# A change to a kernel

A Trainium2 kernel in Tile. Each change is traced through the code before it is run; then its result is given, and at the end why.

## The inputs

From the reference program:

~~~python
D_MODEL = 1024
BATCH = 1
SEQ = 256
DEPTH = 1
DEC_BATCH = 1
DEC_SEQ = 2048
PAST_LEN = 512
GRID_W = 64
N_HEADS = 4
HEAD_DIM = 64
V_DIM = 2 * HEAD_DIM
ATTN_WIDTH = N_HEADS * V_DIM
QK_WIDTH = N_HEADS * 2 * HEAD_DIM
N_FOUR_GROUPS = 4
FOUR_GROUP = 128
FOUR_WIDTH = N_FOUR_GROUPS * FOUR_GROUP
PROJ_WIDTH = 2 * QK_WIDTH + ATTN_WIDTH + FOUR_WIDTH
MIX_WIDTH = ATTN_WIDTH + FOUR_WIDTH
D_FF = 4 * D_MODEL
ROPE_BASE = 10000.0
ROPE_AXIS_DIM = HEAD_DIM // 2
Q_BLOCK = 128
EPS = 1e-6
kernel_name = "hybrid_diffattn_fnet_prefix_dit_step"
_drawn_inputs = setup_inputs
def setup_inputs(seed: int = 0) -> dict:
    key = jax.random.key(seed)
    ks = jax.random.split(key, 24)
    f32 = jnp.float32
    nrm = lambda k, shape, s: (jax.random.normal(k, shape, f32) * s)
    return {
        'x_prompt': nrm(ks[0], (BATCH, SEQ, D_MODEL), 1.0),
        'x_sample': nrm(ks[1], (DEC_BATCH, DEC_SEQ, D_MODEL), 1.0),
        'c': nrm(ks[2], (DEC_BATCH, D_MODEL), 1.0),
        'cache_k': nrm(ks[3], (DEC_BATCH, DEPTH, PAST_LEN, N_HEADS, 2, HEAD_DIM), 1.0),
        'cache_v': nrm(ks[4], (DEC_BATCH, DEPTH, PAST_LEN, N_HEADS, V_DIM), 1.0),
        'c_ctx': nrm(ks[5], (D_MODEL,), 1.0),
        'w_mod': nrm(ks[6], (DEPTH, D_MODEL, 6 * D_MODEL), 0.5 * D_MODEL ** -0.5),
        'b_mod': nrm(ks[7], (DEPTH, 6 * D_MODEL), 0.02),
        'norm1_g': 1.0 + nrm(ks[8], (DEPTH, D_MODEL), 0.02),
        'w_in': nrm(ks[9], (DEPTH, D_MODEL, PROJ_WIDTH), D_MODEL ** -0.5),
        'q_norm_g': 1.0 + nrm(ks[10], (DEPTH, HEAD_DIM), 0.02),
        'k_norm_g': 1.0 + nrm(ks[11], (DEPTH, HEAD_DIM), 0.02),
        'lambda_q1': nrm(ks[12], (DEPTH, HEAD_DIM), 0.1),
        'lambda_k1': nrm(ks[13], (DEPTH, HEAD_DIM), 0.1),
        'lambda_q2': nrm(ks[14], (DEPTH, HEAD_DIM), 0.1),
        'lambda_k2': nrm(ks[15], (DEPTH, HEAD_DIM), 0.1),
        'subln_g': 1.0 + nrm(ks[16], (DEPTH, V_DIM), 0.02),
        'w_four': nrm(ks[17], (DEPTH, N_FOUR_GROUPS, FOUR_GROUP, FOUR_GROUP), FOUR_GROUP ** -0.5),
        'w_out': nrm(ks[18], (DEPTH, MIX_WIDTH, D_MODEL), MIX_WIDTH ** -0.5),
        'norm2_g': 1.0 + nrm(ks[19], (DEPTH, D_MODEL), 0.02),
        'w1': nrm(ks[20], (DEPTH, D_MODEL, D_FF), D_MODEL ** -0.5),
        'w2': nrm(ks[21], (DEPTH, D_FF, D_MODEL), D_FF ** -0.5),
    }
def setup_inputs(seed=0):
    import zlib
    import numpy as np
    out = dict(_drawn_inputs(seed))
    spreads = {}
    factors = {'cache_k': 4.783,
     'cache_v': 4.024,
     'norm1_g': 3.117,
     'q_norm_g': 8.0,
     'k_norm_g': 2.759,
     'lambda_q1': 8.0,
     'lambda_k1': 3.667,
     'lambda_q2': 64.0,
     'lambda_k2': 8.0,
     'subln_g': 23.943,
     'norm2_g': 6.17}
    for name, (base, spread) in spreads.items():
        noise = np.random.default_rng([zlib.crc32(name.encode()), seed]).standard_normal(out[name].shape)
        drawn = base * np.exp(spread * noise) if base else spread * noise
        out[name] = __import__('jax').numpy.asarray(drawn.astype(out[name].dtype))
    for name, factor in factors.items():
        out[name] = (out[name] * factor).astype(out[name].dtype)
    return out
~~~

## The kernel

This version passes the check below. Parts that the changes do not touch are left out, as marked.

~~~python
import functools
import math
from contextlib import ExitStack
import numpy as np
import concourse.bass as bass
import concourse.tile as tile
from concourse import mybir
from concourse.masks import make_identity
F32 = mybir.dt.float32
F32R = mybir.dt.float32r
AF = mybir.ActivationFunctionType
ALU = mybir.AluOpType
# ... lines 13 to 15 left out
P = 128
D = 1024
KD = D // P
NP = 256
NS = 2048
NT = NP + NS
PAST = 512
H = 4
# ... lines 24 to 27 left out
TSTEP, AVS = 5.2, 6
FULL = (4, 14)
PSCALE = 512 / math.sqrt(256 * 128)
def f32(ap):
    return ap.bitcast(F32)
def body(tc, a, out):
    nc = tc.nc
    ctx = ExitStack()
    with ctx:
        const = ctx.enter_context(tc.tile_pool(name="const", bufs=1))
        dram = ctx.enter_context(tc.tile_pool(name="dram", bufs=1, space=DRAM))
        def cst(name, shape, dt=F32):
            return const.tile(shape, dt, tag=name, name=name)
        def scratch(name, shape):
            return dram.tile(shape, F32, tag=name, name=name)
        fp, fs = scratch("fp", [NP, 512]), scratch("fs", [NS // 2, 512])
        fsum, fdif, frev = (scratch(x, [NS // 2, 512]) for x in ("fsum", "fdif", "frev"))
        vs = scratch("vs", [NS, 512])
        NK = (PAST + NS, NP)
# ... lines 47 to 53 stand in the diff
        gates = [scratch(f"gate{n}", [2, D]) for n in range(2)]
        hop = [[scratch(f"hd{p}_{b}", [P, 4, 384]) for b in range(3)] for p in range(8)]
        tsum = [scratch(f"tsum{k}", [P, 3, 512]) for k in range(16)]
        sop = [[scratch(f"sd{p}_{b}", [P, 16, 384]) for b in range(3)] for p in range(8)]
        ident = cst("ident", [P, P])
        make_identity(nc, ident)
        mhalf = cst("mhalf", [P, 16])
        nc.vector.memset(mhalf, -0.5)
        ones = cst("ones", [P, 1])
        nc.vector.memset(ones, 1.0)
        modc = cst("modc", [P, 48, 2])
        scale1 = cst("scale1", [P, KD, 2])
        scale2 = cst("scale2", [P, KD, 2])
        cols = cst("cols", [P, P])
# ... lines 68 to 74 left out
        def mm3(ps, lh, ll, rh, rl, first, last):
            nc.tensor.matmul(ps, lh, rh, start=first, stop=False)
            nc.tensor.matmul(ps, lh, rl, start=False, stop=False)
            nc.tensor.matmul(ps, ll, rh, start=False, stop=last)
# ... lines 79 to 88 left out
        def setup_cond(pool, pps, rows):
            e = pool.tile([16, P], F32, tag="t2", name="e", bufs=6)
            nc.scalar.activation(e, rows[0:16, :], AF.Exp, scale=-1.0)
# ... lines 92 to 95 left out
            nc.tensor.transpose(pr, rows, ident)
            nc.vector.tensor_copy(cols, pr)
            nc.vector.tensor_scalar_mul(cols[:, 96:97], cols[:, 96:97], 1.0 - LAM_INIT)
        GN = []
        def load_gains(pool):
            shift(pool, 64, "p")
            GN.extend(pool.tile([P, P], F32, tag=f"{x}g", name=f"{x}g", bufs=1) for x in "qk")
            qg, kg = GN
            for t, n in ((qg, "q_norm_g"), (kg, "k_norm_g")):
                nc.gpsimd.dma_start(t[:, 0:64], a[n].partition_broadcast(P).rearrange("p o d -> p (o d)"))
            lq = pool.tile([P, 512], F32, tag="ff", name="lq", bufs=4)[:, 0:256].rearrange("p (n d) -> p n d", d=64)
            for i, n in enumerate(("lambda_q1", "lambda_q2", "lambda_k1", "lambda_k2")):
                nc.gpsimd.dma_start(lq[:, i, :], a[n].partition_broadcast(P).rearrange("p o d -> p (o d)"))
# ... lines 109 to 128 left out
        def mod_bias(gi, pm):
            b = cols[:, 32 + gi * 4:32 + gi * 4 + 4].unsqueeze(2).to_broadcast([P, 4, 2])
            nc.vector.tensor_add(modc[:, gi * 4:gi * 4 + 4, :], pm, b)
        def mod_group(t2, pps, gi, w):
            pr = pps.tile([P, 512], F32, tag="pg", name=f"pr{gi}")
            for k in range(KD):
                nc.tensor.matmul(pr[0:2, :], cols[:, k:k + 9:8], w[k // 2][:, k % 2, :], start=(k == 0), stop=(k == KD - 1))
            r = t2(f"mr{gi}")
            nc.scalar.copy(r[0:2, :], pr[0:2, :])
            pm = pps.tile([P, 4, 2], F32, tag="pm", name=f"pm{gi}")
            for j in range(4):
                nc.tensor.transpose(pm[:, j, :], r[0:2, j * P:(j + 1) * P], ident[0:2, 0:2])
            mod_bias(gi, pm)
        def mod_group_v(t2, sums, gi, w):
            for s in range(2):
                acc = t2(f"macc{gi}_{s}")
                for k in range(KD):
                    wk, sc = w[k // 2][:, k % 2, :], cols[:, 8 * s + k:8 * s + k + 1]
                    if k == 0:
                        nc.vector.tensor_scalar_mul(acc, wk, sc)
                    else:
                        nc.vector.scalar_tensor_tensor(acc, wk, sc, acc, op0=ALU.mult, op1=ALU.add)
                nc.vector.tensor_reduce(sums[:, gi % 4, s, :], acc.rearrange("p (c i) -> p c i", i=32), axis=AX.X, op=ALU.add,
                                        apply_transpose=True)
        FIN = {}
        def quads(t2, nm):
            z = t2(nm)[:, 0:224]
            nc.gpsimd.memset(z, 0.0)
            nc.gpsimd.tensor_add(z[:, 96:128], ident[:, 0:32], ident[:, 32:64])
            for q in (2, 3):
                nc.gpsimd.tensor_add(z[:, 96:128], z[:, 96:128], ident[:, 32 * q:32 * q + 32])
            return z
        def mod_sums(t2, pps, sums, gi):
            z = quads(t2, f"quad{gi}")
            FIN[gi] = pm = pps.tile([P, 4, 2, 4], F32, tag="pm", name=f"pm{gi}")
            for q in range(4):
                nc.tensor.matmul(pm, z[:, 96 - 32 * q:224 - 32 * q], sums[:, :, :, q::4], start=(q == 0), stop=(q == 3))
        def mod_finish(gi):
            nc.vector.tensor_add(modc[:, gi * 4:gi * 4 + 16, :].rearrange("p (g j) s -> p g j s", j=4),
                                 FIN.pop(gi).rearrange("p g s j -> p g j s"),
                                 cols[:, 32 + gi * 4:48 + gi * 4].rearrange("p (g j) -> p g j", j=4).unsqueeze(3).to_broadcast([P, 4, 4, 2]))
        def gate_store(t2, pps, n):
            c0 = (16, 40)[n]
            pr = pps.tile([P, 512], F32, tag="pg", name=f"pgate{n}")
            gr = t2(f"gr{n}")
            nc.tensor.transpose(pr[0:16, 0:P], modc[:, c0:c0 + 8, :].rearrange("p k s -> p (k s)"), ident)
            nc.scalar.copy(gr[0:16, 0:P], pr[0:16, 0:P])
            for s in range(2):
                nc.scalar.dma_start(gates[n][s].rearrange("(k p) -> k p", p=P), gr[s:16:2, 0:P])
        def gate_load(dst, n, s):
            nc.sync.dma_start(dst, gates[n][s:s + 1, :].partition_broadcast(P).rearrange("p o d -> p (o d)"))
        def mk_scale(dst, c0, gcol):
            nc.vector.tensor_scalar_add(dst, modc[:, c0:c0 + KD, :], 1.0)
            nc.vector.tensor_mul(dst, dst, cols[:, gcol:gcol + KD].unsqueeze(2).to_broadcast([P, KD, 2]))
        NRS = []
        def norm_sq(pool, xt, nm):
            junk = pool.tile([P, D], mybir.dt.bfloat16, tag="nsq", name=f"nsq{nm}", bufs=1)
            ss = pool.tile([P, 1], F32, tag="nss", name=f"nss{nm}")
            nc.scalar.activation(junk, xt, AF.Square, accum_out=ss)
            nc.vector.tensor_scalar(ss, ss, 1.0 / D, EPS, op0=ALU.mult, op1=ALU.add)
            rs = pool.tile([P, 1], F32, tag="nrs", name=f"nrs{nm}")
            pow_mhalf(rs, ss, 1)
            NRS.append(rs)
        def norm_scale(xt, dst=None):
            nc.vector.tensor_scalar_mul(xt if dst is None else dst, xt, NRS.pop())
        def norm(pool, xt, nm, dst=None):
            norm_sq(pool, xt, nm)
            norm_scale(xt, dst)
        def mod_T(pool, pps, xn, scale, shift0, s, nm, bufs=1):
            hT = pool.tile([P, KD, P], F32, tag="hT", name=f"hT{nm}", bufs=bufs)
            for b in range(2):
                pt = pps.tile([P, 4, P], F32, tag="pt", name=f"pt{nm}_{b}")
                for j in range(4):
                    k = b * 4 + j
                    nc.tensor.transpose(pt[:, j, :], xn[:, k * P:(k + 1) * P], ident)
                for j in range(4):
                    k = b * 4 + j
                    nc.scalar.activation(hT[:, k, :], pt[:, j, :], AF.Identity,
                                         bias=modc[:, shift0 + k, s:s + 1], scale=scale[:, k, s:s + 1])
            return hT
        right = ExitStack()
        with ExitStack() as c1:
            p1 = c1.enter_context(tc.tile_pool(name="p1", bufs=2))
            wp = c1.enter_context(tc.tile_pool(name="p1w", bufs=1))
            pp = c1.enter_context(tc.tile_pool(name="p1p", bufs=2, space=PSUM))
            pps = c1.enter_context(tc.tile_pool(name="p0p", bufs=1, space=PSUM))
            N1 = NT // P
# ... lines 216 to 218 left out
            def t2r(nm):
                return po.tile([P, 512], F32R, tag="t2r", name=nm, bufs=6)
            X, HH, PJ, RS, QK = {}, {}, {}, {}, {}
            def load(i):
                X[i] = p1.tile([P, D], F32, tag="x", name=f"x{i}")
# ... lines 224 to 233 left out
            def proj(i, g):
                ps = pp.tile([P, 512], F32, tag="pj", name=f"pj{i}_{g}", bufs=4)
                hh, hl = HH[i]
                for k in range(KD):
                    mm3(ps, hh[:, k, :], hl[:, k, :], wh[g][k], wl[g][k], k == 0, k == KD - 1)
                PJ[i, g] = ps
            def squares(i, m):
                if m == 0:
                    RS[i] = (p1.tile([P, 16], F32, tag="qss", name=f"qss{i}"), p1.tile([P, 16], F32, tag="qrs", name=f"qrs{i}"))
                ss, rs = RS[i]
                sq = t2(f"sq{i}_{m}")
                nc.scalar.activation(sq, PJ[i, m], AF.Square)
                nc.vector.tensor_reduce(ss[:, m * 8:m * 8 + 8], sq.rearrange("p (g d) -> p g d", d=64), axis=AX.X, op=ALU.add)
                c = slice(m * 8, m * 8 + 8)
                nc.vector.tensor_scalar(ss[:, c], ss[:, c], 1.0 / 64, EPS, op0=ALU.mult, op1=ALU.add)
                nc.gpsimd.tensor_tensor(rs[:, c], ss[:, c], mhalf[:, c], op=ALU.pow)
# ... lines 250 to 293 left out
            def head_T(src, nm):
                pt = pp.tile([P, 4, P], F32, tag="pt", name=f"pt{nm}")
# ... lines 296 to 383 left out
            with tc.manual_schedule():
                with tc.tile_pool(name="p0r", bufs=3) as rows, tc.tile_pool(name="p0m", bufs=KD - 3, side="right") as more:
                    rw = load_cond(p1)
                    wm = []
                    for k in range(KD):
                        wm.append((rows if k < 3 else more).tile([P, 2048], F32, tag="row", name=f"wm{k}"))
# ... lines 390 to 395 left out
                    pt0 = [pp.tile([P, 4, P], F32, tag="pt", name=f"pta0_{b}") for b in range(2)]
# ... lines 397 to 415 left out
                W = {(g, x): [(wp if g == 2 else wr).tile([P, 512], F32R, tag=f"w{x}{g}_{k}", name=f"w{x}{g}_{k}") for k in range(KD)]
                     for g in (1, 0, 3, 2) for x in "hl"}
                wh, wl = ([W[g, x] for g in range(4)] for x in "hl")
                with tc.tile_pool(name="p0h", bufs=6, reuse_waits="tile") as halves:
                    wraw = []
                    def w_half(n):
                        k, h = divmod(n, 2)
                        wraw.append(halves.tile([P, 1024], F32, tag="half", name=f"win{k}_{h}"))
# ... lines 424 to 436 left out
                    pm = pps.tile([P, 10, 2], F32, tag="pg", name="pm10")
                    pq = pps.tile([P, 2, 6], F32, tag="pm", name="pm6")
# ... lines 439 to 496 left out
                            pt1[b] = pp.tile([P, 4, P], F32, tag="pt", name=f"pta1_{b}")
# ... lines 498 to 501 left out
                po = c1.enter_context(tc.tile_pool(name="p1o", bufs=2, reuse_waits="tile"))
# ... lines 503 to 550 left out
            V = nc.vector
# ... lines 552 to 633 left out
        with ExitStack() as c2:
# ... lines 635 to 638 left out
            pp = c2.enter_context(tc.tile_pool(name="f_p", bufs=2, space=PSUM, reuse_waits="tile"))
            ys = [yp.tile([P, NS], F32, tag=f"ys{g}", name=f"ys{g}") for g in range(4)]
            cw = []
            def yT(dst, g, A, B, w, mirror_dst, parity=False):
# ... lines 643 to 653 left out
                def go():
# ... lines 655 to 660 left out
                    V = nc.gpsimd if g == 3 else nc.vector
# ... lines 662 to 723 left out
            REV = {}
            def reverse(n, t):
                d, T = DD[n], n // P // 2
# ... lines 727 to 730 left out
            def even_odd(n, t):
                if (n, t) not in REV:
                    reverse(n, t)
                d, T, ps = DD[n], n // P // 2, REV.pop((n, t))
# ... lines 735 to 762 left out
            with tc.manual_schedule():
# ... lines 764 to 779 left out
                def group_parts(h):
                    r = fw.tile([P, 2, 2, P], F32, tag=f"cw{h}", name=f"cw{h}")
                    nc.scalar.copy(r, pws[h].rearrange("p (g t c) -> p g t c", g=2, t=2))
                    cw.extend(r[:, j] for j in range(2))
                A = [None] * 4
# ... lines 785 to 798 left out
                for g in range(4):
# ... lines 800 to 802 left out
                    B = evac(pa, 1, 512, f"o{g}_1")
# ... lines 804 to 812 left out
                for n, (ea, ma, eb, mb), w, p in (
# ... lines 814 to 817 left out
                    for g in range(4):
                        if n in "pl":
                            nA, nB = (ab_half(g, q, (PR, S3)[n == "l"], MT[m][0], n) for q, m in enumerate((ma, mb)))
# ... lines 821 to 835 left out
        WOUT, LASTO, MIX0 = [], [], []
        c3o = ExitStack()
        with ExitStack() as c3_:
            aks = [kv_even.enter_context(tc.tile_pool(name="a_ke", bufs=1, side="right", reuse_waits="tile")),
                   c3_.enter_context(tc.tile_pool(name="a_ko", bufs=1, side="right", reuse_waits="tile"))]
            at = c3_.enter_context(tc.tile_pool(name="a_t", bufs=2, reuse_waits="tile"))
# ... lines 842 to 845 left out
            pS = c3_.enter_context(tc.tile_pool(name="a_ps", bufs=5, space=PSUM, reuse_waits="tile"))
            PCUT = 1024
            @functools.cache
            def PRO():
                return pPO.tile([P, 512], F32, tag="po", name="po")
            class Head:
                def __init__(self, s, h):
# ... lines 853 to 856 left out
                    self.tok0 = (NP, 0)[s] // P
                    self.hc = slice(h * P, h * P + P)
                def load_k(self):
                    ak = self.ak = kp if self.s else aks[self.h % 2]
                    self.KS = []
                    for m in range(2):
                        t = ak.tile([P, self.nk], F32R, tag=f"KS{m}_{self.s}", name=f"KS{m}{self.nm}")
                        nc.sync.dma_start(f32(t), kd[self.s][self.h, m])
                        self.KS.append(t)
                def load_v(self):
                    s, h, ak = self.s, self.h, self.ak
                    self.V = ak.tile([P, self.nkt, 2, P], F32R, tag=f"V_{s}", name=f"V{self.nm}")
                    nc.sync.dma_start(f32(self.V), vd[s][h])
                    self.vf = {}
                    if not s:
                        for kb in FULL:
                            t = ak.tile([P, 2, P], F32, tag=f"vf{kb}", name=f"vf{kb}{self.nm}")
                            r = (kb - 4) * P
                            nc.sync.dma_start(t, vs[r:r + 2 * P, self.hc].rearrange("(t p) e -> p t e", p=P))
# ... lines 876 to 878 left out
            class Group:
                def __init__(self, hd, g):
                    self.hd, self.g, self.nm = hd, g, f"{hd.nm}_{g}"
                    self.S, self.mx, self.sm, self.p0, self.p1, self.tot = {}, {}, {}, {}, {}, {}
                    self.pt, self.A = {}, {}
                    self.po, self.half = None, []
                    self.nmul = 0
                    self.edge = 20 * g - 1 if hd.h == hd.s == 0 and g < 2 else None
                    self.last = hd.h == H - 1 and g == NS // 256 - 1
                    self.drain = hd.h == H - 1 and g == NS // 256 - 2
                def qload(self):
                    self.Q = at.tile([P, 2, 2, 256], F32R, tag="Q", name=f"Q{self.nm}", bufs=3)
                    nc.sync.dma_start(f32(self.Q), qd[self.hd.s][self.hd.h, self.g])
                    if self.nm == "s0_0":
                        shift(at, 128, "a")
                    self.op = aks[0] if self.last else at
                    self.s0e = self.op.tile([P, 2], F32, tag="s0e", name=f"s0e{self.nm}", bufs=1 if self.last else 6)
                def bank(self, nm, tag):
                    if self.edge is not None:
                        self.edge += 1
                        n = self.edge % (7 if self.last or self.drain else 8)
                        if n == 7:
                            return PRO()
                        tag = "pt" if n > 4 else "S"
                    if self.g == 1 and self.edge == 32:
                        self.edge = None
                    return (pS if tag == "S" else pT).tile([P, 512], F32, tag=tag, name=nm)
                def fill(self, j, m, b):
# ... lines 907 to 911 left out
                    w = min(512, self.hd.nk - b * 512)
                    S = self.bank(f"S{self.nm}_{j}_{m}_{b}", "S")
                    for x in range(2):
                        nc.tensor.matmul(S[:, :w], self.Q[:, x, m, j * P:j * P + P], self.hd.KS[m][:, b * 512:b * 512 + w],
# ... lines 916 to 919 left out
                def comb(self, j, m):
                    nc.vector.tensor_reduce(self.mx[j][:, m, 6:7], self.mx[j][:, m, 0:self.hd.nbk], axis=AX.X, op=ALU.max, negate=True)
                def exp(self, j, m, b):
                    nk, nm = self.hd.nk, f"{self.nm}_{j}"
# ... lines 924 to 930 left out
                    else:
                        x = int(c0 >= PCUT)
                        if (j, x) not in self.p1:
                            self.p1[j, x] = at.tile([P, min(nk, (PCUT, 2560 - PCUT)[x])], F32, tag=f"P1{x}_{self.hd.s}", name=f"P1{nm}_{x}")
                        dst = self.p1[j, x][:, c0 - x * PCUT:c0 - x * PCUT + w]
                    nc.scalar.activation(dst, S, AF.Exp, bias=self.mx[j][:, m, 6:7], accum_out=self.sm[j][:, m, b:b + 1])
                def combine(self, j):
                    nk, tot = self.hd.nk, self.tot[j]
                    nc.vector.tensor_reduce(tot[:, 0:2], self.sm[j][:, :, 0:self.hd.nbk], axis=AX.X, op=ALU.add)
                    nc.vector.reciprocal(tot[:, 2:3], tot[:, 1:2])
                    nc.gpsimd.tensor_scalar(tot[:, 3:4], tot[:, 0:1], tot[:, 2:3], nlam, op0=ALU.mult, op1=ALU.mult)
                    nc.gpsimd.tensor_scalar(self.s0e[:, j:j + 1], tot[:, 0:1], tot[:, 0:1], EPS, op0=ALU.mult, op1=ALU.mult)
                    for x in range(2):
                        lo, hi = (512 if j and self.last else 0, PCUT)[x], min(nk, (PCUT, 2560)[x])
# ... lines 945 to 948 left out
                        nc.gpsimd.tensor_scalar(p, p, tot[:, 3:4], 0.0, op0=ALU.mult, op1=ALU.add)
                        nc.gpsimd.tensor_add(d, d, p)
                def combine_v(self, j):
                    d = self.p0[j][:, 0:512]
                    nc.vector.scalar_tensor_tensor(d, self.p1[j, 0][:, 0:512], self.tot[j][:, 3:4], d, op0=ALU.mult, op1=ALU.add)
                def tr(self, kb):
                    if not kb:
                        self.edge = -1 if self.last else None
                    if self.drain and kb == 10:
                        self.edge = -1
                    pt = self.bank(f"pt{self.nm}_{kb}", "pt")
                    for t in range(2):
                        for j in range(2):
                            c = (t * 2 + j) * P
                            nc.tensor.transpose(pt[:, c:c + P], self.p0[j][:, (kb + t) * P:(kb + t + 1) * P], ident)
                    self.pt[kb] = pt
                def ah(self, kb):
                    full = kb in self.hd.vf
                    t = at.tile([P, 512], F32 if full else F32R, tag="af" if full else "ah", name=f"ah{self.nm}_{kb}", bufs=2 if full else 4)
                    (nc.vector.tensor_copy if self.drain and kb == FULL[0] else nc.scalar.copy)(t, self.pt[kb])
                    self.A[kb] = [t]
                def al(self, kb):
                    t = at.tile([P, 512], F32R, tag="al", name=f"al{self.nm}_{kb}", bufs=4)
                    nc.vector.tensor_sub(t, self.pt[kb], f32(self.A[kb][0]))
                    self.A[kb].append(t)
                def mul(self, kb):
                    if self.po is None:
                        self.po = PRO()
                    A = self.A.pop(kb)
                    for t in range(2):
                        c = slice(t * 256, t * 256 + 256)
                        first = self.nmul == 0
                        self.nmul += 1
                        last = self.nmul == self.hd.nkt
                        if len(A) == 1:
                            x = P if kb in self.half and not t else 0
                            nc.tensor.matmul(self.po[:, x:256], self.hd.vf[kb][:, t, :], A[0][:, t * 256 + x:t * 256 + 256], start=first, stop=last)
                        else:
                            mm3(self.po[:, 0:256], self.hd.V[:, kb + t, 0, :], self.hd.V[:, kb + t, 1, :], A[0][:, c], A[1][:, c], first, last)
                def mul_part(self, kb):
                    self.half.append(kb)
                    nc.tensor.matmul(self.po[:, 0:P], self.hd.vf[kb][:, 0, :], self.A[kb][0][:, 0:P], start=False, stop=False)
# ... lines 991 to 1015 stand in the diff
                    self.tl = [at.tile([P, 10], F32, tag="tlp", name=f"tl{self.nm}_{j}") for j in range(2)]
                def scores(self, j, m):
                    for x in range(2):
                        nc.tensor.matmul(PRO()[:, 256:512], self.Q[:, x, m, j * P:j * P + P], self.hd.KS[m],
                                         start=False, stop=(x == 1), skip_group_check=True)
                def rowmax(self, j, m):
                    nc.vector.tensor_reduce(self.tl[j][:, m:m + 1], PRO()[:, 256:512], axis=AX.X, op=ALU.max, negate=True)
                def exp(self, j, m):
                    d = at.tile([P, 256], F32, tag=f"P{m}_1", name=f"P{m}{self.nm}_{j}", bufs=2 - m)
                    (self.p1 if m else self.p0)[j] = d
                    nc.scalar.activation(d, PRO()[:, 256:512], AF.Exp, bias=self.tl[j][:, m:m + 1], accum_out=self.tl[j][:, 2 + m:3 + m])
                def combine(self, j):
                    t, p = self.tl[j], self.p1[j]
                    nc.vector.reciprocal(t[:, 4:5], t[:, 3:4])
                    nc.gpsimd.tensor_scalar(t[:, 5:6], t[:, 2:3], t[:, 4:5], nlam, op0=ALU.mult, op1=ALU.mult)
                    nc.gpsimd.tensor_scalar(self.s0e[:, j:j + 1], t[:, 2:3], t[:, 2:3], EPS, op0=ALU.mult, op1=ALU.mult)
                    nc.gpsimd.tensor_scalar(p, p, t[:, 5:6], 0.0, op0=ALU.mult, op1=ALU.add)
                    nc.gpsimd.tensor_add(self.p0[j], self.p0[j], p)
                def ah(self):
                    t = at.tile([P, 512], F32R, tag="ahp", name=f"ah{self.nm}", bufs=1)
                    nc.scalar.copy(t, self.pt[0])
                    self.A[0] = [t]
                def al(self):
# ... lines 1039 to 1055 stand in the diff
            T = TSTEP
            u = T / 5.0
            def load_wout():
                ak = aks[0]
                wv = a["w_out"][0].rearrange("(k p) n -> p k n", p=P)
                ts = [ak.tile([P, NK[0]], F32R, tag=f"KS{m}_0", name=f"wout{m}") for m in range(2)]
                ts.append(ak.tile([P, NK[0] // P, 2, P], F32R, tag="V_0", name="wout2").rearrange("p t x e -> p (t x e)"))
                for n, k in ((0, 0), (0, 1), (1, 2), (1, 3), (2, 4), (2, 5), (2, 6), (2, 7)):
# ... lines 1064 to 1079 stand in the diff
                add(base - 18 * T + 0.7 if h else -3.04 * T, hd.load_k)
                add(base - 14 * T + 0.7 if h else 0.9 * T, hd.load_v)
                add(base + 2 * T + 0.7, hp.load_k)
                add(base + 2 * T + 0.71, hp.load_v)
                gp = Prompt(hp, 0)
                G = [base + (AVS + 4 * g) * T for g in range(8)]
                add(G[1] - 3 * T, gp.qload)
                for j in range(2):
                    for m in range(2):
# ... lines 1089 to 1097 stand in the diff
                    for st in range(4):
                        j, m = divmod(st, 2)
                        t0 = base + st * T
                        for b in range(hd.nbk):
                            add(t0 - T + (0.76 + 0.66 * b) * u, gr.fill, j, m, b)
                            add(t0 - T + (1.26 + 0.66 * b) * u, gr.rowmax, j, m, b)
                            add(t0 + 0.66 * b * u, gr.exp, j, m, b)
                        add(t0 - 0.45 * u, gr.comb, j, m)
                        if m:
                            add(t0 + (4.5 if gr.last and j else 5.9) * u, gr.combine, j)
                            if gr.last and j:
                                add(t0 + T + 5.3 * u, gr.combine_v, j)
                    kbs = list(range(0, hd.nkt, 2))
                    for q in range(4):
                        w = base + (AVS + q) * T
                        if q % 2 == 0:
                            order = [kbs.pop(0) for _ in range(2)]
                            tr_t, ah_t, al_t = [0.7, 2.2], [3.3, 3.8], [4.6, 5.2]
                        else:
                            order = [kbs.pop(0) for _ in range(3)]
                            tr_t, ah_t, al_t = [0.7, 2.2, 3.86], [3.3, 3.8, 4.4], [None, 4.6, 5.2]
                        for n, kb in enumerate(order):
                            add(w + tr_t[n] * u, gr.tr, kb)
                            add(w + (2.0 if gr.drain and kb == FULL[0] else ah_t[n]) * u, gr.ah, kb)
                            if al_t[n]:
                                add(w + al_t[n] * u, gr.al, kb)
                            add(w + T + (3.9 + 0.01 * n) * u, gr.mul, kb)
# ... lines 1125 to 1140 stand in the diff
        ORDER = (1, 6, 2, 7, 5, 4, 3)
        NF = DFF // P // 2
        w1s = a["w1"][0].rearrange("(k p) f -> p k f", p=P)
        RAW, HR = {}, {}
        def bf(q):
            b, f = divmod(q, NF)
            return b, (NF - 1 - f if b % 2 else f)
        def raw(nm, src):
            t = ms1.tile([P, 512], F32, tag="raw", name=nm, bufs=8)
            nc.sync.dma_start(t.rearrange("p (k f) -> p k f", f=src.shape[-1]) if len(src.shape) == 3 else t, src)
            return t
        def w_load(q):
            RAW[q] = {}
# ... lines 1154 to 1168 left out
        def op(nm, shared=True):
# ... lines 1170 to 1172 left out
        def t_load(n):
            p, k = PO[n // 16], n % 16
            TR[n] = []
            for rc in {1: (11,), 2: (21,), 3: (22,), 5: (0,), 7: (1,), 6: (2,), 4: (2, 21)}[p]:
                r, c = divmod(rc, 10)
                src = w2s[:, r - 1, k, (c - 1) * 512:c * 512] if r else tsum[k][:, c]
                TR[n].append(raw(f"b{rc}_{n}", src))
        def t_prep(n):
# ... lines 1181 to 1183 left out
            hi, lo = op(f"T{n}", n % (16 + AHEAD) < OPB)
            nc.scalar.copy(hi, src)
# ... lines 1186 to 1191 left out
        def s_prep(m):
# ... lines 1193 to 1195 left out
            nc.scalar.copy(hi, src)
# ... lines 1197 to 1204 left out
        ITEMS.append((NQ - 1, 3))
# ... lines 1206 to 1209 left out
        def w_cast(n):
            if n < len(ITEMS):
                q, p = wset(ITEMS[n][0]), ITEMS[n][1]
                if (q, p) not in WO5:
                    WO5[q, p] = op(f"W{q}_{p}")
                    nc.scalar.copy(WO5[q, p][0], RAW[q][LEFT[p]])
                    LO.append((q, p))
# ... lines 1217 to 1221 left out
        def h_halves(b, p, x):
            HR[b, p] = []
            for n in range(2):
                t = ms2s.tile([P, 2, 384], F32R, tag=f"s{x}", name=f"hs{b}_{p}_{n}", bufs=2)
                nc.sync.dma_start(f32(t), hop[p][b][:, 2 * n:2 * n + 2, :])
                HR[b, p].append((slice(2 * n, 2 * n + 2), f32(t)))
# ... lines 1228 to 1230 left out
        def h_parts(b, p):
# ... lines 1232 to 1238 left out
            src = src if isinstance(src, list) else [(slice(0, 4), src)]
            def high():
                for c, t in src:
                    nc.scalar.copy(hi[:, c, :], t)
# ... lines 1243 to 1273 left out
        NTH = NT // P // 2
# ... lines 1275 to 1277 left out
        with c3o, ExitStack() as c4, ExitStack() as c4x, ExitStack() as c4w:
            tm = c4.enter_context(tc.tile_pool(name="o_m", bufs=2, reuse_waits="tile"))
            wl1 = c4.enter_context(tc.tile_pool(name="o_wl", bufs=1, reuse_waits="tile"))
            t4 = c4.enter_context(tc.tile_pool(name="o_t", bufs=2, reuse_waits="tile"))
            shift(t4, 128, "o")
            wh1 = c4.enter_context(tc.tile_pool(name="o_wh", bufs=1, reuse_waits="tile"))
            tg = c4.enter_context(tc.tile_pool(name="o_g", bufs=2, reuse_waits="tile"))
            tx = c4x.enter_context(tc.tile_pool(name="o_x", bufs=2, reuse_waits="tile"))
            wp0 = c4w.enter_context(tc.tile_pool(name="o_w0", bufs=1, reuse_waits="tile"))
            pp = c4.enter_context(tc.tile_pool(name="o_p", bufs=2, space=PSUM, reuse_waits="tile"))
            g1 = [tg.tile([P, D], F32, tag=f"g1_{s}", name=f"g1_{s}", bufs=1) for s in range(2)]
            WO = [[[q.tile([P, 512], F32R, tag=f"wo{x}{hf}_{k}", name=f"wo{x}{hf}_{k}") for k in range(KD)] for x, q in zip("hl", qs)]
                  for hf, qs in ((0, (wp0, wp0)), (1, (wh1, wl1)))]
            M, XT, XN, HT, PS = {}, {}, {}, {}, {}
            def w_split(hf, k0=0, k1=KD):
# ... lines 1293 to 1300 stand in the diff
                    XT[i] = [f32(ms2s.tile([P, 2, 384], F32R, tag="sh", name=f"xo{i}_{hf}", bufs=2)).rearrange("p a b -> p (a b)")[:, 0:512]
                             for hf in range(2)]
                    for hf in range(2):
                        nc.sync.dma_start(XT[i][hf], src[:, hf * 512:hf * 512 + 512])
                else:
# ... lines 1306 to 1325 stand in the diff
                nc.vector.tensor_sub(ml, mT, f32(mh))
                M[i] = [[t[:, k, :] for k in range(KD)] for t in (mh, ml)]
            def x_half(i, hf):
                return XT[i][hf] if i == LAST else XT[i][:, hf * 512:hf * 512 + 512]
            def out_mm(i, hf, k0=0, k1=KD):
                mh, ml = M[i]
                if not k0:
                    PS[i, hf] = pp.tile([P, 512], F32, tag="po", name=f"po4_{i}_{hf}", bufs=3)
                po = PS[i, hf]
                wh, wl = WO[hf]
                for k in range(k0, k1):
                    mm3(po, mh[k], ml[k], wh[k], wl[k], k == 0, k == KD - 1)
            def out_post(i, hf):
                s = 1 if i < 2 else 0
# ... lines 1340 to 1348 left out
            def x_norm(i):
                XN[i] = tg.tile([P, D], F32, tag="xn", name=f"xn{i}")
                norm(t4, XT[i], f"b{i}", XN[i])
            def finish(i):
# ... lines 1353 to 1355 left out
                b, c = t // 3, slice(t % 3 * P, t % 3 * P + P)
# ... lines 1357 to 1363 left out
                T = [t4.tile([P, 4, P], F32, tag="ht", name=f"ht{n}_{t}", bufs=6) for n in range(4)]
                nc.gpsimd.tensor_sub(T[0], b12, b11)
                nc.gpsimd.tensor_sub(T[1], b22, T[0])
                nc.gpsimd.tensor_sub(T[2], b22, b12)
                nc.gpsimd.tensor_sub(T[3], T[1], b21)
                for p, src in ((1, b11), (6, T[1]), (2, b21), (7, T[2]), (5, T[0]), (4, T[3]), (3, b22)):
                    nc.sync.dma_start(hop[p][b][:, :, c], src)
            with tc.manual_schedule():
                N4 = len(seq)
                s0, s1, s2 = seq[:3]
                mix_load(s1)
                x_load(s0)
# ... lines 1376 to 1379 left out
                mix(s0)
                w_split(1, 1, 4)
                out_mm(s0, 1, 0, 2)
                for fn in LASTO[:2]:
                    fn()
                w_split(1, 4)
                out_mm(s0, 1, 2, 4)
                for fn in LASTO[2:]:
                    fn()
                mix(s1)
                out_mm(s0, 1, 4)
# ... lines 1391 to 1397 left out
                out_post(s0, 1)
                out_mm(s0, 0)
                out_post(s1, 1)
                mix(s2)
                out_post(s0, 0)
                x_store(s0)
                x_norm(s0)
# ... lines 1405 to 1410 left out
                finish(s0)
                for n, i in enumerate(seq[2:], 2):
# ... lines 1413 to 1444 left out
        with c5r, ExitStack() as c5:
            hp.update((p, c5.enter_context(tc.tile_pool(name=f"m_h{p}", bufs=1, reuse_waits="tile"))) for p in (3, 4, 5, 7, 2))
            shift(hp[3], 64, "h")
            t5 = c5.enter_context(tc.tile_pool(name="m_t", bufs=2, reuse_waits="tile"))
            pp = c5.enter_context(tc.tile_pool(name="m_p", bufs=2, space=PSUM, reuse_waits="tile"))
            PSB, U, G = {}, {}, {}
# ... lines 1451 to 1458 left out
            def ts_load(k):
                TS[k] = ms1.tile([P, 4, 384], F32, tag="hr", name=f"ts{k}", bufs=3).rearrange("p a b -> p (a b)").rearrange("p (n c) -> p n c", n=3)
# ... lines 1461 to 1467 left out
            def mms(q, p):
                b = q // NF
                bank = {1: "A", 2: "A", 6: "B", 7: "B", 5: "C", 3: "C", 4: "D"}[p]
                first = p in (1, 6, 5, 4)
                if first:
                    PSB[q, bank] = pp.tile([P, 384], F32, tag=f"p{bank}", name=f"p{bank}{q}")
                ps = PSB[q, bank]
                (wh, wl), (hh, hl) = WO5[wset(q), p], HO[b, p]
                for k in range(4):
                    c = slice(k * P, k * P + P)
                    nc.tensor.matmul(ps, wh[:, c], hh[:, k, :], start=first and k == 0, stop=False, skip_group_check=True)
                    nc.tensor.matmul(ps, wh[:, c], hl[:, k, :], start=False, stop=False, skip_group_check=True)
                    nc.tensor.matmul(ps, wl[:, c], hh[:, k, :], start=False, stop=k == 3, skip_group_check=True)
                return ps
            SQ = []
            def squares():
                for q, nm, z in SQ:
                    g = t5.tile([P, 384], F32, tag=f"g{nm}", name=f"g{nm}_{q}")
                    nc.scalar.activation(g, z, AF.Relu)
                    nc.scalar.activation(g, g, AF.Square)
                    G[q, nm] = g
                SQ.clear()
            def post(q, p, ps):
# ... lines 1491 to 1493 left out
                if p == 1:
                    nc.scalar.copy(new("s"), ps)
                elif p == 6:
                    nc.vector.tensor_add(new("2"), ps, U[q, "s"])
                elif p == 2:
                    SQ.append((q, "11", ps))
                elif p == 7:
                    nc.vector.tensor_add(new("3"), ps, U[q, "s"])
                else:
# ... lines 1503 to 1507 left out
                    SQ.append((q, {5: "22", 4: "21", 3: "12"}[p], z))
            def g_add(q, n):
                g11, g12, g21, g22 = (G[q, x] for x in ("11", "12", "21", "22"))
# ... lines 1511 to 1513 left out
                elif n == 1:
                    nc.gpsimd.tensor_sub(t, G[q, 0], g11)
                elif n == 2:
                    nc.gpsimd.tensor_sub(t, g11, g12)
                else:
                    nc.gpsimd.tensor_sub(t, g21, G[q, 1])
                G[q, n] = t
            def g_stores(q, n):
                b, fp = bf(q)
                for p, x in (((1, "11"), (4, "22"), (2, "21")) if n == 0 else ((5, 0), (6, 1), (7, 2), (3, 3))):
                    nc.sync.dma_start(sop[p][b][:, fp, :], G[q, x])
            FIN = {}
            def flat(nm):
                return ms1.tile([P, 4, 384], F32, tag="hr", name=nm, bufs=3).rearrange("p a b -> p (a b)")
            def fin_norm():
                rs = fss[:, 3:4]
                xn = FIN["x"] = flat("xnf")
                for hf in range(2):
                    nc.scalar.activation(xn[:, hf * 512:hf * 512 + 512], XT[LAST][hf], AF.Square, accum_out=fss[:, hf:hf + 1])
# ... lines 1533 to 1538 left out
            def fin_T(n):
# ... lines 1540 to 1542 left out
                bank, k0, k1 = (("C", 0, 3), ("D", 3, 6), ("D", 6, 8))[n]
                pt = pp.tile([P, 384], F32, tag=f"p{bank}", name=f"ptf{n}")
# ... lines 1545 to 1554 left out
            def fin_sums(n):
                b11, b21, b12, b22 = FIN["a"][:, 0], FIN["a"][:, 1], FIN["h"][:, 0:4, :], FIN["h"][:, 4:8, :]
                if n == 0:
                    T = FIN["T"] = flat("tf").rearrange("p (n k t) -> p n k t", n=3, t=P)
                    nc.vector.tensor_sub(T[:, 0], b12, b11)
                    nc.vector.tensor_sub(T[:, 1], b22, T[:, 0])
                else:
                    T = FIN["T"]
# ... lines 1563 to 1568 left out
            FINISH = {10: (fin_norm, ()), 12: (fin_scale, ()), 13: (fin_T, (0,)), 14: (fin_T, (1,)), 15: (fin_T, (2,)),
# ... lines 1570 to 1572 left out
            with tc.manual_schedule():
                for n, (q, p) in enumerate(ITEMS):
                    b, last = q // NF, q % NF == NF - 1 and q // NF < 2
# ... lines 1576 to 1596 left out
                    fn, args = FINISH.get(n, (None, ()))
# ... lines 1598 to 1660 left out
        with ExitStack() as c6:
            wk = own["wk"] = c6.enter_context(tc.tile_pool(name="y_w", bufs=2, reuse_waits="tile"))
            t6 = own["t6"] = c6.enter_context(tc.tile_pool(name="y_t", bufs=2, reuse_waits="tile"))
            pp = c6.enter_context(tc.tile_pool(name="y_p", bufs=2, space=PSUM, reuse_waits="tile"))
# ... lines 1665 to 1763 left out
    return dict(att=att, four=four, xnew=xnew)
# ... lines 1765 to 1815 left out
~~~

## The check

Each version is built for the chip and then run in the instruction-level simulator with its race detector on. The run must end, and the outputs must be finite and agree with the reference within bounds. A version can fail by a data race, a semaphore race, a deadlock, NaN or inf, wrong values, a read of memory that it has not written, or a refusal by the build. The simulator fills memory that was never written with NaN and refuses most reads of bytes that still belong to an earlier tile. Tile gives a tile its slot at its first write; tiles of one tag take their slots in the order in which the code first writes them, while other ready work may be reordered; a deadlock over slots is found when the kernel is built. The race detector takes semaphore waits and drains, with what follows from them, as order. Queue order serves between TensorE's matmuls and transposes, except in the row-tile case below; on another engine it does not order a compute instruction's write after an earlier compute instruction's read, whatever the distance. It also counts as data races, when nothing orders them, two engines on one PSUM bank and 32-partition quadrant, reads included; two matmuls from different row tiles of one tiling mode into one bank and quadrant; and two Pool instructions in which different Q7 cores both read or both write the same 16 partitions, the cores being counted from each operand's start partition. A wait on an engine's compute instruction covers its earlier compute instructions. Most reads of SBUF or PSUM bytes last written under another tensor's name are refused, padding included.

## Change 1, to the kernel above

~~~diff
--- before.py
+++ after.py
@@ -47,7 +47,8 @@
         kd = [scratch(f"kd{s}", [H, 2, P, NK[s]]) for s in range(2)]
         vd = [scratch(f"vd{s}", [H, P, NK[s] // P, 2, P]) for s in range(2)]
         qd = [scratch(f"qd{s}", [H, (NS, NP)[s] // 256, P, 2, 2, 256]) for s in range(2)]
-        att = [scratch(f"att{i}", [P, 512]) for i in range(NT // P)]
+        att = [scratch(f"att{i}", [512, 2 * P]) for i in range(NT // 256)]
+        rsd = [scratch(f"rs{h}", [NT // 256, 256]) for h in range(H)]
         four = scratch("four", [512, NT])
         xnew = [scratch(f"xnew{i}", [P, D]) for i in range(NT // P)]
         HB = NT // 2
@@ -991,25 +992,29 @@
                 def o1(self):
                     self.oT = self.op.tile([P, 256], F32, tag="oT", name=f"oT{self.nm}", bufs=1 if self.last else 2)
                     nc.scalar.copy(self.oT, self.po[:, 0:256])
+                def oq(self):
+                    self.osq = self.op.tile([P, 256], F32, tag="osq", name=f"osq{self.nm}", bufs=1)
+                    nc.scalar.activation(self.osq, self.oT, AF.Square)
                 def o2(self):
                     for j in range(2):
-                        nc.tensor.transpose(self.po[:, 256 + j * P:256 + j * P + P], self.oT[:, j * P:j * P + P], ident)
-                def o3(self):
-                    self.o = self.op.tile([P, 256], F32, tag="o", name=f"o{self.nm}")
-                    nc.vector.tensor_copy(self.o, self.po[:, 256:512])
-                def o4(self):
-                    osq = self.op.tile([P, P], F32, tag="osq", name=f"osq{self.nm}", bufs=1)
+                        nc.tensor.matmul(PRO()[:, 256 + j:257 + j], self.osq[:, j * P:j * P + P], ones, start=True, stop=True)
+                def o5(self):
                     self.oss = self.op.tile([P, 4], F32, tag="oss", name=f"oss{self.nm}")
-                    for j in range(2):
-                        nc.scalar.activation(osq, self.o[:, j * P:j * P + P], AF.Square, accum_out=self.oss[:, j:j + 1])
-                def o5(self):
-                    nc.vector.scalar_tensor_tensor(self.oss[:, 0:2], self.oss[:, 0:2], 1.0 / P, self.s0e, op0=ALU.mult, op1=ALU.add)
+                    nc.vector.scalar_tensor_tensor(self.oss[:, 0:2], PRO()[:, 256:258], 1.0 / P, self.s0e, op0=ALU.mult, op1=ALU.add)
                     pow_mhalf(self.oss[:, 2:4], self.oss[:, 0:2], 2)
+                def place(self):
+                    return nc.gpsimd if self.last else nc.sync, self.hd.tok0 // 2 + self.g
                 def o6(self):
-                    for j in range(2):
-                        c = slice(j * P, j * P + P)
-                        nc.gpsimd.tensor_scalar(self.o[:, c], self.o[:, c], self.oss[:, 2 + j:3 + j], 0.0, op0=ALU.mult, op1=ALU.add)
-                        (nc.gpsimd if self.last else nc.sync).dma_start(att[self.hd.tok0 + self.g * 2 + j][:, self.hd.hc], self.o[:, c])
+                    q, n = self.place()
+                    q.dma_start(rsd[self.hd.h][n].rearrange("(j p) -> p j", p=P), self.oss[:, 2:4])
+                def o7(self):
+                    q, n = self.place()
+                    self.rb = self.op.tile([P, 256], F32, tag="rb", name=f"rb{self.nm}", bufs=1)
+                    q.dma_start(self.rb, rsd[self.hd.h][n:n + 1].partition_broadcast(P).rearrange("p o d -> p (o d)"))
+                def o8(self):
+                    q, n = self.place()
+                    nc.gpsimd.tensor_mul(self.oT, self.oT, self.rb)
+                    q.dma_start(att[n][self.hd.hc], self.oT)
             class Prompt(Group):
                 def qload(self):
                     super().qload()
@@ -1039,17 +1044,15 @@
                     t = at.tile([P, 512], F32R, tag="alp", name=f"al{self.nm}", bufs=1)
                     nc.vector.tensor_sub(t, self.pt[0], f32(self.A[0][0]))
                     self.A[0].append(t)
-                def mul(self, j):
+                def mul(self):
                     (ah, al), V = self.A[0], self.hd.V
-                    n = 0
                     for t in range(2):
-                        c = slice((t * 2 + j) * P, (t * 2 + j) * P + P)
-                        for l, r in ((ah[:, c], V[:, t, 0, :]), (ah[:, c], V[:, t, 1, :]), (al[:, c], V[:, t, 0, :])):
-                            n += 1
-                            nc.tensor.matmul(PRO()[:, 256 + j * P:256 + j * P + P], l, r, start=False, stop=(n == 6), skip_group_check=True)
-                def o3(self):
-                    self.o = self.op.tile([P, 256], F32, tag="o", name=f"o{self.nm}")
-                    nc.vector.tensor_copy(self.o, PRO()[:, 256:512])
+                        c = slice(t * 256, t * 256 + 256)
+                        for n, (l, r) in enumerate(((0, ah), (1, ah), (0, al))):
+                            nc.tensor.matmul(PRO()[:, 256:512], V[:, t, l, :], r[:, c], start=False, stop=(t == 1 and n == 2), skip_group_check=True)
+                def o1(self):
+                    self.oT = self.op.tile([P, 256], F32, tag="oT", name=f"oT{self.nm}", bufs=2)
+                    nc.scalar.copy(self.oT, PRO()[:, 256:512])
             ev = []
             def add(t, fn, *args):
                 ev.append((t, len(ev), fn, args))
@@ -1064,16 +1067,10 @@
                     w = f32(ts[n])[:, k % 2 * D:k % 2 * D + D] if n < 2 else f32(ts[n])[:, (k - 4) * D:(k - 3) * D]
                     nc.sync.dma_start(w, wv[:, k, :])
                     WOUT.append(w)
-                MIX0.extend((f32(ts[0])[:, 2 * D:2 * D + 512], f32(ts[2])[:, 4 * D:5 * D].rearrange("p (k t) -> p k t", t=P)))
-                nc.sync.dma_start(MIX0[1][:, 4:8, :], four[:, 0:P].rearrange("(k p) t -> p k t", p=P))
+                MIX0.append(f32(ts[2])[:, 4 * D:5 * D].rearrange("p (k t) -> p k t", t=P))
+                nc.sync.dma_start(MIX0[0][:, 4:8, :], four[:, 0:P].rearrange("(k p) t -> p k t", p=P))
             def mix0_load():
-                nc.sync.dma_start(MIX0[0], att[0])
-            def mix0_tr(gr):
-                MIX0.append(gr.bank("pmx0", "pt"))
-                for k in range(4):
-                    nc.tensor.transpose(MIX0[2][:, k * P:k * P + P], MIX0[0][:, k * P:k * P + P], ident)
-            def mix0_copy():
-                nc.scalar.activation(MIX0[1][:, 0:4, :].rearrange("p k t -> p (k t)"), MIX0[2], AF.Copy, scale=cols[:, 96:97])
+                nc.sync.dma_start(MIX0[0][:, 0:4, :], att[0][:, 0:P].rearrange("(k p) t -> p k t", p=P))
             for h in range(H):
                 hd, hp = Head(0, h), Head(1, h)
                 base = h * 32 * T
@@ -1089,9 +1086,9 @@
                         for t, fn in ((0.4, gp.scores), (0.85, gp.rowmax), (2.7, gp.exp)):
                             add(G[1 + 2 * j + m] + t * u, fn, j, m)
                     add(G[2 + 2 * j] + 8 * u, gp.combine, j)
-                for t, fn, *args in ((0.25, gp.tr, 0), (0.9, gp.ah), (1.4, gp.al), (15.4, gp.mul, 0), (17.0, gp.mul, 1),
-                                     (20.85, gp.o3), (39.5, gp.o4), (40.2, gp.o5), (40.6, gp.o6)):
-                    add(G[5] + (t - 5 if h == H - 1 and t > 30 else t) * u, fn, *args)
+                for t, fn, *args in ((0.25, gp.tr, 0), (0.9, gp.ah), (1.4, gp.al), (17.0, gp.mul), (20.85, gp.o1), (21.3, gp.oq),
+                                     (29.55, gp.o2), (30.6, gp.o5), (33.0, gp.o6), (36.0, gp.o7), (41.0, gp.o8)):
+                    add(G[5] + t * u, fn, *args)
                 for g in range(hd.ng):
                     gr = Group(hd, g)
                     add(base - (4 if h or g > 1 else 3) * T + 0.6 * u if base else -3.03 * T, gr.qload)
@@ -1125,16 +1122,14 @@
                             if q == 3 and not n:
                                 add(w + 3.95 * u, gr.mul_part, kb)
                     w = base + (AVS + 5) * T + 1.0 * u
-                    for t, fn in ((0, gr.o1), (0.4, gr.o2), (0.75 if gr.last else 4.25, gr.o3), (8.5, gr.o4), (9.2, gr.o5), (9.6, gr.o6)):
+                    for t, fn in ((0, gr.o1), (0.4, gr.oq), (2.3, gr.o2), (3.3, gr.o5), (6.0, gr.o6), (9.0, gr.o7), (13.6, gr.o8)):
                         if gr.last and t:
                             LASTO.append(fn)
                         else:
                             add(w + t * u, fn)
                     base += 4 * T
             add(base - 16 * T, load_wout)
-            add(base + T + 0.7 * u, mix0_load)
-            add(base + (AVS - 1) * T + 2.5 * u, mix0_tr, gr)
-            add(base + (AVS - 1) * T + 4.45 * u, mix0_copy)
+            add(base + (AVS - 2) * T + 0.7 * u, mix0_load)
             with tc.manual_schedule():
                 for _, _, fn, args in sorted(ev, key=lambda e: (e[0], e[1])):
                     fn(*args)
@@ -1293,8 +1288,12 @@
                 c = slice(hf * 512, hf * 512 + 512)
                 wh, wl = WO[hf]
                 for k in range(k0, k1):
-                    nc.scalar.copy(wh[k], WOUT[k][:, c])
-                    nc.vector.tensor_sub(wl[k], WOUT[k][:, c], f32(wh[k]))
+                    if k < H:
+                        nc.scalar.activation(wh[k], WOUT[k][:, c], AF.Copy, scale=cols[:, 96:97])
+                        nc.vector.scalar_tensor_tensor(wl[k], WOUT[k][:, c], cols[:, 96:97], f32(wh[k]), op0=ALU.mult, op1=ALU.subtract)
+                    else:
+                        nc.scalar.copy(wh[k], WOUT[k][:, c])
+                        nc.vector.tensor_sub(wl[k], WOUT[k][:, c], f32(wh[k]))
             def x_load(i):
                 src = a["x_prompt"][0][i * P:i * P + P] if i < 2 else a["x_sample"][0][i * P - NP:i * P - NP + P]
                 if i == LAST:
@@ -1306,20 +1305,12 @@
                     XT[i] = tx.tile([P, D], F32, tag="x", name=f"xo{i}", bufs=3)
                     nc.sync.dma_start(XT[i], src)
             def mix_load(i):
-                am = tx.tile([P, 512], F32, tag="am", name=f"am{i}")
-                nc.sync.dma_start(am, att[i])
-                mT = tx.tile([P, 8, P], F32, tag="mT", name=f"mT{i}")
+                M[i] = mT = tx.tile([P, 8, P], F32, tag="mT", name=f"mT{i}")
+                c = i % 2 * P
+                nc.sync.dma_start(mT[:, 0:4, :], att[i // 2][:, c:c + P].rearrange("(k p) t -> p k t", p=P))
                 nc.sync.dma_start(mT[:, 4:8, :], four[:, i * P:i * P + P].rearrange("(k p) t -> p k t", p=P))
-                M[i] = am, mT
             def mix(i):
-                if i == s0:
-                    mT = MIX0[1]
-                else:
-                    am, mT = M[i]
-                    pm = PRO().rearrange("p (k t) -> p k t", t=P)
-                    for k in range(4):
-                        nc.tensor.transpose(pm[:, k, :], am[:, k * P:k * P + P], ident)
-                    nc.scalar.activation(mT[:, 0:4, :], pm, AF.Copy, scale=cols[:, 96:97])
+                mT = MIX0[0] if i == s0 else M[i]
                 mh = tm.tile([P, KD, P], F32R, tag="mh", name=f"mh{i}")
                 ml = tm.tile([P, KD, P], F32R, tag="ml", name=f"ml{i}")
                 nc.vector.tensor_copy(mh, mT)
~~~

### Trace

1. The diff, hunk by hunk.
 - DRAM: `att` becomes nine [512, 256] tensors, feature-major. `rsd` is new: four [9, 256] tensors.
 - `Group`: `o2` transposes become two matmuls into `PRO()[:, 256:258]`. `oq` takes over SBUF tag `osq`, now [P,256], bufs=1. `o3` and `o4` go, `o5` reads PSUM, `o6` and `o7` make a DRAM round trip, tag `rb` has bufs=1, and `o8` scales and stores.
 - `Prompt`: `mul` produces the transposed output in `PRO()[:, 256:512]`, and `o1` is overridden with tag `oT`, bufs=2.
 - `MIX0`: one entry instead of two, and its transpose and copy are removed.
 - Prompt event times: `oq` 21.3, `o2` 29.55, `o5` 30.6, `o6` 33.0, `o7` 36.0, `o8` 41.0, all in u after `G[5]`.
 - Group event times: `oq` 0.4, `o2` 2.3, `o5` 3.3, `o6` 6.0, `o7` 9.0, `o8` 13.6, all in u after w.
 - `w_split`: the gain `cols[:, 96:97]` is folded into weights k<4. `mix_load` and `mix` lose the `am` tile and the transposes.

2. DRAM indices. `place` gives n = `self.hd.tok0 // 2 + self.g`. For s=0, tok0=2, so n = 1..8. For s=1, tok0=0 and g=0, so n=0. Both fit NT//256 = 9. `att[n][self.hd.hc]` is [128, 256], the shape of `oT`. `rsd[h][n]` holds 256 values written as (j p) from `oss[:, 2:4]`, matching tokens j*128+p. `o7` reads that row under the same tensor name after `o6` wrote it. `att[i // 2][:, c:c + P]` with c = i%2*128 picks the right tokens. The indices close.

3. New operands. In `o2`, `self.osq[:, j*P:j*P+P]` is the F32 stationary operand [128,128] and `ones` is [128,1], memset at the start. The output at column 256+j is the per-token sum of squares over features. `o5` has one PSUM tensor input, `PRO()[:, 256:258]`, and one SBUF input, `s0e`, which VectorE allows. `o8` is Pool on SBUF only. In `w_split`, (w·s) − high matches high = w·s rounded, and rows k<4 are the attention rows. The operands close.

4. `Prompt.mul`. Output [e, q] = V.T @ A with `V[:, t, l, :]` stationary and `r[:, c]`, c = t*256.. as moving operand. The `tr` layout c=(t*2+j)*P gives 256 query columns per t. The values are right. It is issued at `G[5]`+17u. With T = 5u, and hb the head's base, that is hb+(AVS+23)T+2u. Group 5 opened its accumulation at hb+(AVS+21)T+3.9u with start=True, which cleared the bank's bits, so the first start=False write in columns 256:512 overwrites. Closed by `first = self.nmul == 0`.

5. Times around group 5, common to every head. For g=5 the group base is hb+20T, so w = hb+(AVS+25)T+1.0u. Writing Z = hb+(AVS+25)T:
 - `gp.o1`: G[5]+20.85u = Z−5u+0.85u.
 - `gp.oq`: G[5]+21.3u = Z−3.7u, first write of the prompt's `osq`.
 - group 5 `o1`: Z+1.0u.
 - group 5 `oq`: Z+1.4u, first write of group 5's `osq`.
 - group 5 `o2`: Z+3.3u.
 - group 6 first `mul` events: Z+3.9u and Z+3.91u.
 - group 5 `o5`: Z+4.3u.
 - `gp.o2`: G[5]+29.55u = Z+4.55u, the reader of the prompt's `osq`.

6. Does one `osq` slot serve both? The tile is `self.op.tile([P, 256], F32, tag="osq", ..., bufs=1)`. `self.op = aks[0] if self.last else at`. For the prompt, g=0, so `last` is false even at h=3. For group 5, `last` is false since it needs g=7. Both use pool `at`, tag `osq`, with one slot. The removed `o4` wrote and used up its `osq` inside one function, so no other tile came between. The new tile lives from `oq` to `o2`.

7. Following the slot. The prompt's tile takes it at Z−3.7u, and its last accessors are the two matmuls of `gp.o2` at Z+4.55u. Group 5's activation, at Z+1.4u, is the next first write of the tag, so it needs those matmuls finished. Can `gp.o2` finish without group 5's `oq`? On TensorE, group 5's `o2` stands at Z+3.3u, before `gp.o2`, and reads group 5's `osq`, so it waits for that activation. The cycle is: group 5 `oq` (ScalarE) waits for `gp.o2` (TensorE), which stands behind group 5 `o2` (TensorE), which waits for group 5 `oq`.

8. Could another order break the cycle? `gp.o2` writes `PRO()[:, 256:258]`, the very columns that group 5's `o2` wrote and its `o5` reads. The write-after-write and write-after-read dependencies hold `gp.o2` behind both. Moving it forward in the queue is therefore barred by data as well, and the events are emitted under `tc.manual_schedule()` in sorted time. Nor can the slots be taken the other way round, since first writes of one tag keep code order. The cycle exists on every schedule, first at h=0.

9. `oT`, bufs=2. Group 4 writes at Z−19u and ends with `o8` at Z−5.4u. The prompt writes at Z−4.15u, and group 5 at Z+1u takes group 4's slot, already released. Group 6 at Z+21u finds both slots released: group 5's `o8` is at Z+14.6u and the prompt's `gp.o8` is at G[5]+41u = Z+16u. This closes.

10. `rb`, bufs=1. Group 5 loads at Z+10u and multiplies at Z+14.6u. `gp.o7` at Z+11u must wait for that multiply while standing in the Sync queue. Group 5's own load and `rsd` store are already ahead of it, so its multiply does not directly need anything behind `gp.o7`. No direct cycle is shown, only a stall in Sync. The later load order is not needed for the verdict.

11. Written-bits of the PRO bank. `gp.o2` uses `start=True` at Z+4.55u, after group 6's first muls (Z+3.9u, kb 0 and 2) and before its next at Z+5u+3.9u. The Trainium skill's PSUM page says such a matmul clears the bits over the whole 2 KiB bank on every quadrant written, here all four. Group 6's next start=False mul would overwrite `po[:, 0:256]` and drop key tiles 0 to 3. This is a second fault, giving wrong values on a chip, if the kernel ever ran there. Group 5's `o2` at Z+3.3u comes after its own last mul (Z−1.1u) and before group 6 opens, so that one is harmless.

12. `MIX0` and the tail. `mix0_load` moves to base+(AVS−2)T+0.7u, where base has advanced 4T past the last group. The last head's prompt `o8` is at hb+(AVS+28)T+u and `mix0_load` at hb+(AVS+30)T+0.7u, so the prompt rows of `att[0]` are stored first in code order and DRAM dependency orders the read. The `LASTO` list now has six entries, two before `LASTO[2:]`, and the order `oq`, `o2`, `o5`.. is kept.

13. Weighing. Two faults stand. The single `osq` slot makes group 5's square wait for the prompt's `o2`, which is ordered behind group 5's own `o2`; this is certain and is met while slots are assigned in the build. The second fault of step 11 would only show once the kernel runs. The forecast is a deadlock over the `osq` slot.

Verdict before the run: it deadlocks (chance of passing: 3 in 100).

### Result

The version deadlocked.

~~~text
DeadlockException: Deadlock detected!
Tile osqs0_5_7345 (needed by I-7346, InstActivation from kernel.py::997) is waiting for a slot of tag 'osq' of pool 'a_t' (bufs=1); all of that tag's slots are held by osqp0_0_7277.
Tile Ss1_0_0_0_3_7362 (needed by I-7363, InstMatmult from kernel.py::916) is waiting for a slot of tag 'S' of pool 'a_ps' (bufs=5); all of that tag's slots are held by Ss0_7_1_1_3_7295, Ss0_7_1_1_4_7301, Ss1_0_0_0_0_7337, Ss1_0_0_0_1_7347, Ss1_0_0_0_2_7352.
If the tiles on a line above must be live at the same time, raise bufs= for their tag or give some of them another tag.
  line 1802, in kernel: with tile.TileContext(nc, schedule_with_timeline_sim=True) as tc:
~~~

## Trying a fix

Step 7 found it: osqs0_5_7345, wanted by I-7346 at line 997, is group 5's square; osqp0_0_7277 is the prompt's tile, holding the only `osq` slot. The Ss1_0_0_0_3_7362 line follows from the halt. Step 11's cleared bits need mending too.

~~~diff
--- before.py
+++ after.py
@@ -1054,4 +1054,7 @@
                     self.oT = self.op.tile([P, 256], F32, tag="oT", name=f"oT{self.nm}", bufs=2)
                     nc.scalar.copy(self.oT, PRO()[:, 256:512])
+                def o2(self):
+                    for j in range(2):
+                        nc.tensor.matmul(PRO()[:, 256 + j:257 + j], self.osq[:, j * P:j * P + P], ones, start=False, stop=True, skip_group_check=True)
             ev = []
             def add(t, fn, *args):
@@ -1087,5 +1090,5 @@
                             add(G[1 + 2 * j + m] + t * u, fn, j, m)
                     add(G[2 + 2 * j] + 8 * u, gp.combine, j)
-                for t, fn, *args in ((0.25, gp.tr, 0), (0.9, gp.ah), (1.4, gp.al), (17.0, gp.mul), (20.85, gp.o1), (21.3, gp.oq),
+                for t, fn, *args in ((0.25, gp.tr, 0), (0.9, gp.ah), (1.4, gp.al), (17.0, gp.mul), (20.85, gp.o1), (28.4, gp.oq),
                                      (29.55, gp.o2), (30.6, gp.o5), (33.0, gp.o6), (36.0, gp.o7), (41.0, gp.o8)):
                     add(G[5] + t * u, fn, *args)
~~~

At 28.4u `gp.oq` stands at Z+3.4u, after group 5's `o2` at Z+3.3u and before `gp.o2` at Z+4.55u, so one slot serves both without a cycle. Group 6's first `mul` at Z+3.9u clears the bits, so the prompt's `start=False` sums overwrite and spare columns 0 to 255. No space is added. The single `rb` slot only stalls; tail faults or space limits behind left-out lines remain the risk. Chance of passing: 74 in 100.

The patched version passed the check.

The run confirms that both hunks together pass the check; it was not run on a chip. Neither hunk was tested alone, so the need for `start=False` rests on step 11's rule. The patch cures the fault. It gives up the prompt square's head start: `gp.oq` now follows group 5's `o2`, leaving 1.15u before `gp.o2`. A second `osq` slot would also break the cycle, at a cost in space.

## Why change 1 failed

Tile gives a slot at the first write, by the check's text, and with `bufs=1` the next first write waits for the holder's last reader. That reader must not stand in a queue behind something that needs the waiting tile. Before the change `o4` made and used up its `osq` inside one function.

The second rule is the Trainium skill's, on its PSUM page: a `start=True` matmul clears the written-bits of its whole bank in the quadrants it writes. The old transposes came before the next group's first `mul`.

On a chip. The build stops while the instructions are being ordered, so no program exists and nothing reaches a chip.

The trace in hindsight. Steps 5 to 7 decided it, and their times hold on a recount. Step 1 counts two old `MIX0` entries, but `mix0_tr` appended a third, which has no effect on the result.

Step 11's second fault was never run by itself. Its arithmetic holds, and the patched version answers it by issuing the prompt's `o2` with `start=False`, after group 6's first `mul` has cleared the bits, so that it overwrites its two columns.

Step 10's stall over `rb` is settled as far as the check goes: the patched version keeps that one slot and the times of `o7` and `o8`, and it built and passed.

To carry over. When a change lets a tile live between separately timed events, list every user of its tag in time order. Wherever all of the tag's slots are held, check that the last use which frees a slot does not wait, in a queue or through data, for something that needs the tile waiting for that slot. For a `start=True` matmul placed in a shared accumulator bank, check also that no other group still has matmuls to add there in the quadrants it writes.
